# A change to a kernel

A Trainium2 kernel in raw Bass. Each change is traced through the code before it is run; then its result is given, and at the end why.

## The inputs

From the reference program:

~~~python
D_MODEL = 1024
BATCH = 1
SEQ = 512
DEPTH = 2
DEC_BATCH = 8
DEC_SEQ = 4
PAST_LEN = 2048
PAGE_SIZE = 128
N_EVEN = (DEPTH + 1) // 2
N_ODD = DEPTH // 2
CONV_K = 3
EPS = 1e-6
A_WIDTH = D_MODEL // 2
B_HEADS = 8
B_KV_HEADS = 2
B_GROUP = B_HEADS // B_KV_HEADS
B_HEAD_DIM = (D_MODEL // 2) // B_HEADS
WINDOW = 128
AB_SPLITS = [A_WIDTH, 2 * A_WIDTH, 3 * A_WIDTH, 3 * A_WIDTH + B_HEADS * B_HEAD_DIM,
             3 * A_WIDTH + (B_HEADS + B_KV_HEADS) * B_HEAD_DIM]
D_IN_AB = 3 * A_WIDTH + (B_HEADS + 2 * B_KV_HEADS) * B_HEAD_DIM
D_MIX_AB = A_WIDTH + B_HEADS * B_HEAD_DIM
C_HEADS = 8
C_DK = 128
C_DV = D_MODEL // C_HEADS
C_DK_T = C_HEADS * C_DK
C_DV_T = C_HEADS * C_DV
D_IN_C = 2 * C_DK_T + 2 * C_DV_T
HGRN_CHUNK = 64
D_FF = ((8 * D_MODEL // 3 + 255) // 256) * 256
kernel_name = 'hybrid_shortconv_swa_hgrn2_convffn_step'
_drawn_inputs = setup_inputs
def setup_inputs(seed: int = 0) -> dict:
    key = jax.random.key(seed)
    ks = jax.random.split(key, 24)
    f32 = jnp.float32
    def nrm(k, shape, scale=1.0):
        return scale * jax.random.normal(k, shape, f32)
    win_buf = min(WINDOW, PAST_LEN)
    return {
        'x_prompt': nrm(ks[0], (BATCH, SEQ, D_MODEL)),
        'x_sample': nrm(ks[1], (DEC_BATCH, DEC_SEQ, D_MODEL)),
        'state_conv_a': nrm(ks[2], (N_EVEN, DEC_BATCH, CONV_K - 1, A_WIDTH)),
        'cache_swa_k': nrm(ks[3], (N_EVEN, DEC_BATCH, win_buf, B_KV_HEADS, B_HEAD_DIM)),
        'cache_swa_v': nrm(ks[4], (N_EVEN, DEC_BATCH, win_buf, B_KV_HEADS, B_HEAD_DIM)),
        'state_hgrn': nrm(ks[5], (N_ODD, DEC_BATCH, C_HEADS, C_DK, C_DV), 0.3),
        'state_ffn_conv': nrm(ks[6], (DEPTH, DEC_BATCH, CONV_K - 1, D_FF), 0.5),
        'norm_mix_pre': 1.0 + nrm(ks[7], (DEPTH, D_MODEL), 0.02),
        'norm_mix_post': 1.0 + nrm(ks[8], (DEPTH, D_MODEL), 0.02),
        'norm_ffn_pre': 1.0 + nrm(ks[9], (DEPTH, D_MODEL), 0.02),
        'norm_ffn_post': 1.0 + nrm(ks[10], (DEPTH, D_MODEL), 0.02),
        'w_in_ab': nrm(ks[11], (N_EVEN, D_MODEL, D_IN_AB), D_MODEL ** -0.5),
        'conv_a_w': nrm(ks[12], (N_EVEN, CONV_K, A_WIDTH), CONV_K ** -0.5),
        'attn_sinks': nrm(ks[13], (N_EVEN, B_HEADS)),
        'w_out_ab': nrm(ks[14], (N_EVEN, D_MIX_AB, D_MODEL), D_MIX_AB ** -0.5),
        'w_in_c': nrm(ks[15], (N_ODD, D_MODEL, D_IN_C), D_MODEL ** -0.5),
        'hgrn_lb_logits': nrm(ks[16], (DEPTH, C_DK_T)),
        'hgrn_norm_g': 1.0 + nrm(ks[17], (N_ODD, C_DV), 0.02),
        'w_out_c': nrm(ks[18], (N_ODD, C_DV_T, D_MODEL), C_DV_T ** -0.5),
        'w_ffn_up': nrm(ks[19], (DEPTH, D_MODEL, 2 * D_FF), D_MODEL ** -0.5),
        'ffn_conv_w': nrm(ks[20], (DEPTH, CONV_K, D_FF), CONV_K ** -0.5),
        'w_ffn_down': nrm(ks[21], (DEPTH, D_FF, D_MODEL), D_FF ** -0.5),
    }
def setup_inputs(seed=0):
    import zlib
    import numpy as np
    out = dict(_drawn_inputs(seed))
    spreads = {}
    factors = {'norm_ffn_post': 2.914, 'hgrn_norm_g': 5.283}
    for name, (base, spread) in spreads.items():
        noise = np.random.default_rng([zlib.crc32(name.encode()), seed]).standard_normal(out[name].shape)
        drawn = base * np.exp(spread * noise) if base else spread * noise
        out[name] = __import__('jax').numpy.asarray(drawn.astype(out[name].dtype))
    for name, factor in factors.items():
        out[name] = (out[name] * factor).astype(out[name].dtype)
    return out
~~~

## The kernel

This version passes the check below. Parts that the changes do not touch are left out, as marked.

~~~python
from contextlib import ExitStack
import numpy as np
import concourse.bass as bass
from concourse import mybir
F32 = mybir.dt.float32
F32R = mybir.dt.float32r
I32 = mybir.dt.int32
ALU = mybir.AluOpType
ACT = mybir.ActivationFunctionType
AX_X = mybir.AxisListType.X
P = 128
D = 1024
TP, NB, TS = 512, 8, 4
T = TP + NB * TS
H = T // 2
KD = D // P
A_W = 512
CA = A_W // P
WIN = 128
NBLK = TP // WIN
HD = 64
GRP = 4
DFF = 2816
# ... lines 24 to 32 stand in the diff
PHASES = [("in_ab", 18, 8), ("out_ab", 8, 8), ("up0", 2 * KF, 8), ("down0", 2 * KD, KFH),
          ("in_c", 4 * HEADS, 8), ("out_c", 8, 8), ("up1", 2 * KF, 8), ("down1", 2 * KD, KFH)]
# ... lines 35 to 44 left out
V_LB = V_CONVF + 2 * 3 * KF
V_NG = V_LB + 16
V_SINK = V_NG + 1
V_SINKS = V_SINK + 8
NV = V_SINKS + 1
# ... lines 50 to 52 left out
def half_of(m):
    n, h = divmod(m, 2)
    kt = [k for name, u, k in PHASES if UNIT0[name] <= n < UNIT0[name] + u][0]
# ... lines 56 to 62 left out
def slot_of(n):
# ... lines 64 to 67 left out
        if n - UNIT0[name] in (2, 3):
            return (8, 4)[n - UNIT0[name] - 2]
# ... lines 70 to 75 stand in the diff
    def mark(self, ins):
        ins.then_inc(self.sem, 1)
# ... lines 78 to 80 left out
def shape_tables():
    slopes = np.exp2(-8.0 * np.arange(1, 9, dtype=np.float32) / 8)
    q, k = np.arange(P)[:, None], np.arange(2 * WIN)[None]
    dist = q + WIN - k
    ok = (dist >= 0) & (dist < WIN)
    bias = np.where(ok[:, None], -slopes[None, :, None] * dist[:, None], NEG).astype(np.float32)
    row = np.arange(P)
    g, j, t = row // 16 % 2, row // 4 % 4, row % 4
# ... lines 89 to 95 stand in the diff
    masks = np.stack(masks, 1).astype(np.int32)
    s, t = np.arange(NB * TS)[:, None], np.arange(NB * TS)[None]
    mask_s = ((s // TS == t // TS) & (s <= t)).astype(np.int32)
    own = (np.arange(3 * NB * TS)[:, None] % (NB * TS) // TS == np.arange(NB)[None]).astype(np.float32)
    own = np.repeat(own[:, :, None], P, 2)
    keep = np.ones((P, T), np.float32)
    keep[:, 0:TP:CH] = 0
    keep[:, TP::TS] = 0
    return {"c_ident": np.eye(P, dtype=np.float32), "c_bias": bias, "c_bias_s": bias_s,
            "c_masks": masks, "c_mask_s": mask_s, "c_own": own, "c_keep": keep}
def build(nc, dram):
    ctx = ExitStack()
    def sb(name, shape, dt=F32, at=ctx):
        return at.enter_context(nc.sbuf_tensor(name, shape, dt))
    def bank(name):
        return ctx.enter_context(nc.psum_tensor(name, [P, 512], F32))
    def sem(name):
        return ctx.enter_context(nc.semaphore(name))
    with ctx:
        x = sb("x", [P, KD, T])
        rstd = sb("rstd", [P, T])
        S = [sb(f"scratch{i}", [P, T]) for i in range(4)]
        vec = sb("vec", [P, NV])
# ... lines 119 to 122 left out
        ident = sb("ident", [P, P])
# ... lines 124 to 134 left out
        with ExitStack() as at:
# ... lines 136 to 143 left out
            with ExitStack() as a:
# ... lines 145 to 170 left out
                with ExitStack() as b:
                    Gk, G, qn, vv, gn, sg, eG, kd, qG, E1, E2 = [
# ... lines 173 to 185 stand in the diff
                    Snew = sb("Snew", [P, NB, P], F32, b)
                    vbd = sb("vbd", [3 * NB * TS, NB, P], F32R, b)
                    own = sb("own", [3 * NB * TS, NB, P], F32, b)
                    masks = sb("masks", [P, 1 + len(SPANS), CH], I32, b)
                    mask_s = sb("mask_s", [NB * TS, NB * TS], I32, b)
                    keep = sb("keep", [P, T], F32, b)
            with ExitStack() as a:
# ... lines 193 to 199 stand in the diff
        half_done = sem("half_done")
        cols_done = sem("cols_done")
# ... lines 202 to 245 left out
        C = {n: sem(n) for n in names}
# ... lines 247 to 258 left out
        def later(ap, span):
            return ap.rearrange("p (n a s) -> p n a s", a=2, s=span)[:, :, 1, :]
        R0, R1, R2 = [slice(i * NB * TS, (i + 1) * NB * TS) for i in range(3)]
# ... lines 262 to 266 left out
        block = ctx.enter_context(nc.Block())
        @block.sync
        def _(sp_q):
# ... lines 270 to 276 left out
            sp_q.dma_start(vec[:], dram["vec"]).then_inc(vec_in, 16)
            for name, units, kt_ in PHASES:
                if name == "in_ab":
                    for u in range(units):
# ... lines 281 to 283 left out
                        if u == 3:
                            sp_q.dma_start(ident[:], dram["c_ident"]).then_inc(const_in, 16)
# ... lines 286 to 316 left out
        def _(pe):
            def half(m, off, out, moving, kt_base, start, stop, tile_waits=None, ks=None, signal=1, ts=(0, 1), done=None):
# ... lines 319 to 322 left out
                for k in ks or range(kts):
# ... lines 324 to 328 left out
                    for q, (w, mv) in enumerate(passes):
                        for t in ts:
                            mm = pe.matmul(acc[out][:, t, 0:H], w[slot][:, wc], mv[:, kk_, t * H:(t + 1) * H],
# ... lines 332 to 418 left out
            def values_transposed(part):
# ... lines 420 to 423 left out
                else:
# ... lines 425 to 427 left out
                    for b in range(4):
                        c = TP + (b0 + b) * TS
                        mm = pe.transpose(A[4 - part][0:TS, b * P:(b + 1) * P], v_sb[:, c:c + TS], ident[:])
                mm.then_inc(vT_done, 1)
            def sample_scores():
# ... lines 433 to 435 left out
                for b in range(NB):
                    r = 32 * (b % 4)
                    mm = pe.matmul(A[b // 4][r:r + 32, 0:WIN + TS], qbd[:, b, :], kc[:, b, :], start=True, stop=True)
                mm.then_inc(s_done, 1)
            def sample_probs_transposed():
                pe.wait_ge(p_ready, 1)
                pe.wait_ge(vT_copied, 3)
                for c in range(2):
                    pe.transpose(A[2][:, c * P:(c + 1) * P], pr_s[:, c, 0:WIN], ident[:])
                    mm = pe.transpose(A[3][0:TS, c * P:(c + 1) * P], pr_s[:, c, WIN:WIN + TS], ident[:])
                mm.then_inc(pT_done, 1)
            def sample_out():
                pe.wait_ge(pT_copied, 2)
                for v, p, new in ((vc, pT_s, False), (vnew, pT_n, True)):
                    for b in range(NB):
                        for i in range(4):
                            rows, g = slice(32 * i, 32 * i + 32), 16 * (i // 2)
                            at, r = 32 * b + g, 32 * (b % 4) + g
                            mm = pe.matmul(A[2][rows, at:at + 16], v[:, b, rows], p[:, b // 4, r:r + 16],
                                           start=not new and b == 0, stop=new, skip_group_check=True)
                mm.then_inc(o_done, 1)
            def scores(s):
# ... lines 458 to 460 left out
                for j in range(2):
                    for g in range(2):
                        rows = slice(64 * g, 64 * g + 64)
                        mm = pe.matmul(A[g][:, j * 256 + lo_k:j * 256 + 256],
                                       q_sb[rows, 2 * pair + j, n * WIN:(n + 1) * WIN],
                                       k_sb[rows, (n - 1) * WIN + lo_k:(n + 1) * WIN], start=True, stop=True)
                mm.then_inc(s_done, 1)
            def probs_transposed(s):
# ... lines 469 to 472 left out
                for c in range(1 if s < 2 else 0, 2):
                    for j in range(GRP):
                        mm = pe.transpose(A[2 + c][:, j * P:(j + 1) * P], pr[s % 2][:, j, c * WIN:(c + 1) * WIN], ident[:])
                mm.then_inc(pT_done, 1)
            def attention_out(s):
# ... lines 478 to 480 left out
                for c in range(first, 2):
                    for g in range(2):
                        rows = slice(64 * g, 64 * g + 64)
                        mm = pe.matmul(A[2][rows, 0:256], vtok[:, n - 1 + c, rows], pT[:, c, 256 * g:256 * g + 256],
                                       start=c == first, stop=c == 1)
                mm.then_inc(o_done, 1)
# ... lines 487 to 524 left out
            def ffn(layer):
# ... lines 526 to 554 left out
                    down(i, False)
                down(KD // 2 - 1, False)
# ... lines 557 to 583 stand in the diff
                    if t == 0:
                        pe.wait_ge(C["diag_ready"], prev + 1)
                        pe.wait_ge(C["diag_exp"], 2 * prev + 2)
                        pe.wait_ge(C["kdT_copied"], prev + 1)
                        levels(prev, 0)
                        pe.wait_ge(C["v_hi"], prev + 1)
# ... lines 590 to 607 stand in the diff
                        for z in range(2):
                            pe.matmul(A[z][:, :], kt_s[:], vbd[:, 4 * z:4 * z + 4, :], start=True, stop=True
                                      ).then_inc(C["us_done"], 1)
# ... lines 611 to 626 stand in the diff
                    if t == 4:
                        pe.wait_ge(C["snew_ready"], 2 * prev + 2)
                        pe.wait_ge(C["osq_ready"], prev + 1)
                        pe.matmul(A[0][:, 0:H], ones[:], S[2][:, 0:H], start=True, stop=True)
# ... lines 631 to 649 stand in the diff
                    pe.wait_ge(evac, TILE0["in_c"] + u - 1 + 4 * hd)
                    for e in range(2):
                        if prev is None and (u, e) == (2, 0):
# ... lines 653 to 676 left out
        def _(act):
            step = Steps(act_step)
            def split(m, off):
# ... lines 680 to 691 left out
                cols, to = slice(kt0 * P, (kt0 + kts) * P), half_at(slot, h_)
                act.copy(w_hi[slot][:, to:to + kts * P], raw[n % 4][:, cols]).then_inc(hi_ready, 1)
# ... lines 694 to 729 left out
            def sums_out(pre, t):
                act.wait_ge(sq_summed, 2 * pre - 1 + t)
                act.copy(S[2][:, cols(t)], A[2 + t][:, 0:H]).then_inc(sums_taken, 1)
# ... lines 733 to 736 left out
            for k in range(KD):
                act.wait_ge(x_in[k], 16)
                c = gain_col(MIX_PRE, 0) + k
                act.activation(h_hi[:, k, :], x[:, k, :], ACT.Copy, scale=vec[:, c:c + 1]).then_inc(h_hi_ready, 1)
# ... lines 741 to 775 left out
            def normalise(s):
                act.wait_ge(p_sum, 2 * s + 4)
                w = slice(WIN, 2 * WIN) if s < 2 else slice(0, 2 * WIN)
                for j in range(GRP):
                    i_ = act.activation(pr[s % 2][:, j, w], pr[s % 2][:, j, w], ACT.Copy,
# ... lines 781 to 894 left out
            def after_down(post, gain=None, name=None):
# ... lines 896 to 915 left out
                for k in range(KD):
# ... lines 917 to 922 left out
                    if k < 4:
                        to, table = ((keep, "c_keep"), (masks, "c_masks"), (mask_s, "c_mask_s"), (own, "c_own"))[k]
                        act.dma_start(to[:], dram[table]).then_inc(const_c, 16)
                    if k == 5:
                        act.dma_start(S0[:], dram["state0"][0, :, :, :]).then_inc(state0_in, 16)
# ... lines 928 to 932 left out
            def ffn(layer):
                name = f"up{layer}"
                def up(i, s_off, first=False):
                    for u in range(2):
                        pair = CA + KF * layer + u + 2 * i
                        for t in range(4):
# ... lines 939 to 953 left out
                            if t == 3:
# ... lines 955 to 958 left out
                                act.copy(g_hi[:, u + 2 * i, :], S[3][:]).then_inc(g_hi_ready, 1)
# ... lines 960 to 982 left out
            STEPS_C = 7
            def hgrn_tick(t, prev, cur):
                if prev is not None:
                    if t == 0:
                        act.wait_ge(C["gn_ready"], prev + 1)
                        step.mark(act.activation(sg[:], sg[:], ACT.Exp, scale=-1.0))
                        step.wait(act)
                        step.mark(act.activation(sg[:], sg[:], ACT.Ln, bias=1.0))
                        step.wait(act)
# ... lines 992 to 999 stand in the diff
                    if t == 4:
# ... lines 1001 to 1008 left out
                        act.dma_start(dram["o_sp"][prev, :, :], Sst[:, NCH - 1, :]).then_inc(state_out, 16)
                if cur is not None:
                    if t == 1:
# ... lines 1012 to 1014 left out
                        step.mark(act.activation(S[1][:], S[1][:], ACT.Ln, bias=1.0))
# ... lines 1016 to 1032 stand in the diff
                        act.wait_ge(C["ff_ready"], cur + 1)
                        act.activation(S[1][:], Gk[:], ACT.Ln).then_inc(C["lf_ready"], 1)
                    if t == 3:
                        act.wait_ge(C["G_ready"], cur + 1)
# ... lines 1037 to 1047 stand in the diff
                if cur is not None:
                    if t == 4:
# ... lines 1050 to 1058 stand in the diff
                    if t == 7:
                        act.wait_ge(state0_in, 16 * cur + 16)
                        act.wait_ge(C["eG_ready"], cur + 1)
                        if prev is not None:
                            act.wait_ge(state_out, 32 * prev + 32)
                        for b in range(NB):
                            last = TP + (b + 1) * TS - 1
# ... lines 1066 to 1071 stand in the diff
                        step.mark(act.copy(v_hi_s[:], A[2][R0, 0:P]))
                        step.wait(act)
                        act.copy(v3_s[R2, :], v_hi_s[:])
                        act.copy(v3_s[R0, :], v_hi_s[:]).then_inc(C["v_hi"], 1)
            def head(hd, prev, s_off):
                for t in range(8):
                    for q in halves_at(t, prev is None):
# ... lines 1079 to 1083 left out
            base = step.n
# ... lines 1085 to 1096 left out
        def _(dve):
            step = Steps(dve_step)
            def split(m, off):
# ... lines 1100 to 1105 left out
                cols, to = slice(kt0 * P, (kt0 + kts) * P), slice(half_at(slot, h_), half_at(slot, h_) + kts * P)
                dve.tensor_tensor(w_lo[slot][:, to], raw[n % 4][:, cols], w_hi[slot][:, to], ALU.subtract
                                  ).then_inc(lo_ready, 1)
            def col(c, k):
# ... lines 1110 to 1115 left out
            def conv(src, w0, w1, count, sample_count):
# ... lines 1117 to 1124 left out
                dve.scalar_tensor_tensor(ys, sp[:, :, 0:TS], w0, ys, ALU.mult, ALU.add).then_inc(conv_done, 1)
            def square_added(k):
                dve.wait_ge(sq_ready, k + 1)
                if k == 1:
                    dve.tensor_tensor(S[2][:], S[0][:], S[1][:], ALU.add).then_inc(sq_added, 2)
                else:
                    dve.wait_ge(sq_added, k)
                    dve.tensor_tensor(S[2][:], S[2][:], S[k % 2][:], ALU.add).then_inc(sq_added, 1)
# ... lines 1133 to 1319 left out
            def after_down(post, layer, u_done, name=None):
# ... lines 1321 to 1323 left out
                if pre == 4:
                    for t in range(2):
                        dve.wait_ge(rstd_ready, 2 * post + 1 + t)
                        scaled(0, t)
                        for k in range(KD):
                            at = step.n
# ... lines 1330 to 1353 left out
            def ffn(layer):
                name = f"up{layer}"
                def first_unit(t):
                    pair = CA + KF * layer
                    if t == 1:
# ... lines 1359 to 1361 left out
                        dve.tensor_tensor(S[0][:], S[0][:], rstd[:], ALU.mult).then_inc(rescaled, 1)
                        dve.wait_ge(rescaled, RESCALED[name] + 1)
                    else:
                        dve.wait_ge(gate_ready, pair + CA + 1)
                        dve.tensor_tensor(S[3][:], S[3][:], S[2][:], ALU.mult).then_inc(rescaled, 1)
                        dve.wait_ge(g_hi_ready, pair + 1)
                        dve.tensor_tensor(g_lo[:, 0, :], S[3][:], g_hi[:, 0, :], ALU.subtract).then_inc(g_ready, 1)
                def up(i, s_off, first=False):
                    for u in range(2):
# ... lines 1371 to 1373 left out
                        for t in range(4):
# ... lines 1375 to 1379 left out
                            if t == 1:
                                dve.wait_ge(half_done, 2 * UNIT0[name] + 4 * u + 2 + 8 * i)
                                dve.wait_ge(sp_ready, pair)
                                dve.tensor_tensor(tok2(S[0][:]), acc_v[0], tok2(rstd[:]), ALU.mult).then_inc(evac, 1)
                            if t == 2:
                                conv(S[0], col(w, j), col(w + KF, j), pair, pair)
                            if t == 3:
                                dve.wait_ge(half_done, 2 * UNIT0[name] + 4 * u + 4 + 8 * i)
                                dve.wait_ge(gate_ready, pair + CA + 1)
                                dve.tensor_tensor(tok2(S[3][:]), acc_v[1], tok2(S[2][:]), ALU.mult).then_inc(evac, 1)
# ... lines 1390 to 1392 left out
                base = step.n
                up(0, 0, True)
                per = step.n - base
                base = step.n
# ... lines 1397 to 1418 left out
            def level_ops(l, cur):
                v, g, gk = [z.rearrange("p (n a s) -> p n a s", a=2, s=SPANS[l]) for z in (lev[l][:], G[:, 0:TP], Gk[:, 0:TP])]
                mid = g[:, :, 0, SPANS[l] - 1:SPANS[l]].broadcast_to([P, TP // (2 * SPANS[l]), SPANS[l]])
# ... lines 1422 to 1428 stand in the diff
                dve.wait_ge(C["u_done"], prev + 1)
                step.mark(dve.tensor_copy(Sst[:, 0, :], A[0][:, 0:P]))
                for c in range(1, NCH):
# ... lines 1432 to 1438 stand in the diff
            def state_added(prev):
                dve.wait_ge(C["s0_scaled"], prev + 1)
                for z in range(2):
                    dve.wait_ge(C["us_done"], 2 * prev + 1 + z)
                    half_b = slice(4 * z, 4 * z + 4)
                    dve.tensor_tensor(Snew[:, half_b, :], Snew[:, half_b, :],
                                      A[z][:].rearrange("p (a b) -> p a b", a=4), ALU.add).then_inc(C["snew_ready"], 1)
            def kd_ops(cur):
                dve.wait_ge(C["G_ready"], cur + 1)
                step.mark(dve.tensor_tensor(Gk[:], G[:], S[0][:], ALU.add))
# ... lines 1449 to 1455 left out
            def diag_ops(cur):
                gs_ = sample(G[:, TP:T])
                g8 = G[:, 0:TP].rearrange("p (c s) -> p c s", s=8)
                for to, of in ((E1, G), (E2, Gk)):
                    dve.tensor_tensor(to[:, 0:TP].rearrange("p (c s) -> p c s", s=8),
                                      of[:, 0:TP].rearrange("p (c s) -> p c s", s=8),
                                      g8[:, :, 3:4].broadcast_to([P, TP // 8, 8]), ALU.subtract)
                    i_ = dve.tensor_tensor(sample(to[:, TP:T]), sample(of[:, TP:T]),
                                           gs_[:, :, 1:2].broadcast_to([P, NB, TS]), ALU.subtract)
                i_.then_inc(C["diag_diff"], 1)
            def kdT_lo(cur):
                dve.wait_ge(C["kdT_hi"], cur + 1)
                dve.tensor_tensor(kt_s[R2, :], A[1][R0, 0:P], kt_s[R0, :], ALU.subtract).then_inc(C["kdT_copied"], 1)
# ... lines 1469 to 1491 stand in the diff
                out = (S[0], qn, vv, gn)[u]
                if isinstance(cur, int) and cur == 0 and t == 1:
                    first_pair("in_c", (S[0][:], qn[:]))
                    dve.wait_ge(rstd_ready, 10)
                    dve.tensor_tensor(S[0][:], S[0][:], rstd[:], ALU.mult).then_inc(rescaled, 1)
                    dve.wait_ge(rescaled, RESCALED["in_c"] + 1)
                else:
# ... lines 1499 to 1501 left out
                    dve.tensor_tensor(tok2(out[:]), acc_v[u % 2], tok2(rstd[:]), ALU.mult).then_inc(evac, 1)
                if t == 1:
                    dve.wait_ge(evac, tile("in_c", 0) + 4 * cur)
                    dve.tensor_scalar(S[0][:], S[0][:], -80.0, None, ALU.max).then_inc(C["fl_ready"], 1)
                    if isinstance(cur, int) and cur == 0:
                        dve.tensor_tensor(qn[:], qn[:], rstd[:], ALU.mult).then_inc(rescaled, 1)
                        dve.wait_ge(rescaled, RESCALED["in_c"] + 2)
                if t == 7:
                    dve.wait_ge(evac, tile("in_c", 3) + 4 * cur)
                    dve.tensor_scalar(sg[:], gn[:], -80.0, None, ALU.max).then_inc(C["gn_ready"], 1)
            def hgrn_tick(t, prev, cur):
# ... lines 1513 to 1519 stand in the diff
                    if t == 1:
                        dve.wait_ge(C["v_lo"], prev + 1)
# ... lines 1522 to 1535 stand in the diff
                        dve.wait_ge(C["og_ready"], prev + 1)
# ... lines 1537 to 1543 stand in the diff
                if prev is not None and t == 3:
                    if cur is not None:
# ... lines 1546 to 1549 left out
                if cur is None:
                    return
                if t == 2:
# ... lines 1553 to 1566 left out
                    dve.tensor_tensor_scan(G[:], keep[:], S[1][:], 0.0, ALU.mult, ALU.add).then_inc(C["G_ready"], 1)
                if prev is None and t == 3:
                    kd_ops(cur)
                    diag_ops(cur)
                if t == 4:
                    level_ops(0, cur)
                    level_ops(1, cur)
# ... lines 1574 to 1590 stand in the diff
                    if t == 3 and prev is not None:
                        state_added(prev)
                    if t % 2 and not (first and t == 3):
                        head_out(t, hd)
                    if t == 7 and prev is not None:
                        dve.wait_ge(state_out, 32 * prev + 32)
                    for q in halves_at(t, prev is None):
                        if not (first and t == 1):
# ... lines 1599 to 1605 stand in the diff
            step.n = base + STEPS_C * (HEADS - 2)
            head(HEADS - 1, HEADS - 2, 8 * (HEADS - 1))
            assert step.n == base + STEPS_C * (HEADS - 1), step.n - base
# ... lines 1609 to 1613 left out
        @block.gpsimd
        def _(pool):
# ... lines 1616 to 1619 left out
            def add_squares(norm):
# ... lines 1621 to 1624 left out
                pool.tensor_tensor(S[2][:], S[0][:], S[1][:], ALU.add).then_inc(sq_added, 2)
                for t in range(2 if norm % 4 == 1 else 1):
                    q = cols(t) if norm % 4 == 1 else slice(0, T)
                    for k in range(2, KD - 1):
                        pool.wait_ge(sq_ready, SQ0[i] + 1 + k + (KD - 3) * t)
                        pool.wait_ge(sq_added, AD0[i] + k + (KD - 3) * t)
                        pool.tensor_tensor(S[2][:, q], S[2][:, q], S[k % 2][:, q], ALU.add).then_inc(sq_added, 1)
# ... lines 1632 to 1653 left out
            def normalise(s):
                pool.wait_ge(p_sum, 2 * s + 4)
                z = sm_s[:, 5, :].rearrange("p (c a) -> p c a", a=1).broadcast_to([P, 2, WIN + TS])
                pool.tensor_tensor(pr_s[:], pr_s[:], z, ALU.mult).then_inc(p_ready, 1)
            for m in range(12, 36):
                c, r = divmod(m - 12, 6)
                if r == 1:
                    pool.wait_ge(evac, tile("in_ab", 6 + 3 * c))
                    pool.tensor_tensor(S[0][:], S[0][:], rstd[:], ALU.mult).then_inc(gate_ready, 1)
                if r == 3:
                    conv_side(S[3], lambda: st_a[:, c, :, :], lambda: tail_a[:, c, :], c, tile("in_ab", 7 + 3 * c))
                if r == 4:
                    pool.wait_ge(conv_done, c + 1)
                    pool.tensor_tensor(S[1][:], S[1][:], rstd[:], ALU.mult).then_inc(gate_ready, 1)
# ... lines 1668 to 1670 left out
            def ffn(layer):
                base = step.n
                def gate(j, ready, count):
# ... lines 1674 to 1676 left out
                    pool.tensor_tensor(S[2][:], S[2][:], rstd[:], ALU.mult).then_inc(gate_ready, 1)
# ... lines 1678 to 1690 left out
            def hgrn(prev, cur):
                if prev is not None:
                    pool.wait_ge(C["sg_ready"], prev + 1)
                    pool.tensor_tensor(sg[:], sg[:], gn[:], ALU.mult).then_inc(C["gs_ready"], 1)
# ... lines 1695 to 1718 left out
def _layouts(a):
    f = {k: np.asarray(v) for k, v in a.items()}
    xt = np.concatenate([f["x_prompt"][0], f["x_sample"].reshape(NB * TS, D)], 0).T
    def units(w, cols, kt=8):
# ... lines 1723 to 1733 left out
    rows = np.concatenate([A_W + p for p in pair] + [np.arange(A_W)])
# ... lines 1735 to 1784 left out
~~~

## The check

Each version is built for the chip and then run in the instruction-level simulator with its race detector on. The run must end, and the outputs must be finite and agree with the reference within bounds. A version can fail by a data race, a semaphore race, a deadlock, NaN or inf, wrong values, a read of memory that it has not written, or a refusal by the build. The simulator fills memory that was never written with NaN and refuses most reads of bytes that still belong to an earlier tile.

## Change 1, to the kernel above

~~~diff
--- before.py
+++ after.py
@@ -24,9 +24,10 @@
 KF = DFF // P
 KFH = KF // 2
 HEADS = 8
-CH = 128
+CH = 64
 NCH = TP // CH
-SPANS = (64, 32, 16, 8)
+SPANS = (32, 16, 8)
+LEVELS = len(SPANS)
 EPS = 1e-6
 F_FLOOR = 2e-9
 NEG = -1e30
@@ -70,6 +71,10 @@
     return n % 2
 def half_at(slot, h):
     return h * (HALF if slot < 2 else 4 * P)
+def chunks(ap):
+    return ap.rearrange("p (n a s) -> p n a s", a=2, s=CH)
+def out_chunks(banks):
+    return banks[:, :, 0:TP // 2].rearrange("p a (n s) -> p n a s", s=CH)
 class Steps:
     def __init__(self, sem):
         self.sem, self.n = sem, 0
@@ -89,7 +94,7 @@
     dist = t[:, None] + WIN - np.arange(WIN + TS)[None]
     ok = (dist >= 0) & (dist < WIN)
     bias_s = np.where(ok, -slopes[4 * g + j][:, None] * dist, NEG).astype(np.float32)
-    s, t = np.arange(CH)[:, None], np.arange(CH)[None]
+    s, t = np.arange(P)[:, None] % CH, np.arange(CH)[None]
     masks = [(s // 8 == t // 8) & (s <= t)]
     for h in SPANS:
         masks.append((s // (2 * h) == t // (2 * h)) & (s % (2 * h) < h) & (t % (2 * h) >= h))
@@ -173,13 +178,13 @@
                         sb(f"c_{n}", [P, T], F32, b)
                         for n in ("Gk", "G", "qn", "vv", "gn", "sg", "eG", "kd", "qG", "E1", "E2")]
                     lev = [sb(f"lev{i}", [P, TP], F32, b) for i in range(len(SPANS))]
-                    AT = sb("AT", [P, TP], F32, b)
+                    AT = sb("AT", [P, TP // 2], F32, b)
                     AT_s = sb("AT_s", [NB * TS, NB * TS], F32, b)
                     Sst = sb("Sst", [P, NCH, P], F32, b)
-                    vt = sb("vt", [P, NCH, P], F32, b)
+                    vt = sb("vt", [P, NBLK, P], F32, b)
                     vt_s = sb("vt_s", [NB * TS, P], F32, b)
                     v_hi_s = sb("v_hi_s", [NB * TS, P], F32R, b)
-                    kt = sb("kt", [P, NCH, P], F32, b)
+                    kt = sb("kt", [P, NBLK, P], F32, b)
                     kt_s = sb("kt_s", [3 * NB * TS, P], F32R, b)
                     v3_s = sb("v3_s", [3 * NB * TS, P], F32, b)
                     S0 = sb("S0", [P, NB, P], F32, b)
@@ -193,7 +198,9 @@
                 g_hi = sb("g_hi", [P, KF, T], F32R, a)
                 g_lo = sb("g_lo", [P, KF, T], F32R, a)
         acc = [ctx.enter_context(nc.psum_tensor(f"acc{i}", [P, 2, 512], F32)) for i in range(2)]
-        A = [bank(f"aux{i}") for i in range(4)]
+        A = [bank(f"aux{i}") for i in range(2)]
+        A23 = ctx.enter_context(nc.psum_tensor("aux23", [P, 2, 512], F32))
+        A += [A23[:, 0, :], A23[:, 1, :]]
         raw_ready = [sem(f"raw_ready{i}") for i in range(4)]
         hi_ready = sem("hi_ready")
         lo_ready = sem("lo_ready")
@@ -557,27 +564,23 @@
                 if layer == 1:
                     stats(norm + 1, 1)
             ffn(0)
+            def of_chunk(c):
+                return slice(CH * (c % 2), CH * (c % 2) + CH)
             def levels(hd, which):
-                b = (1, 2, 3, 0, 1)[which]
-                lhs, rhs = (E2, E1) if which == 0 else (lev[which - 1], lev[which - 1])
-                for c in range(NCH):
-                    cs = slice(c * CH, (c + 1) * CH)
-                    if which == 1:
-                        mm = pe.matmul(A[b][64 * (c % 2):64 * (c % 2) + 64, 64 * (c // 2):64 * (c // 2) + 64],
-                                       lhs[:, c * CH:c * CH + 64], lhs[:, c * CH + 64:(c + 1) * CH], start=True, stop=True)
-                    elif which == 2:
-                        for n in range(2):
-                            at, col = 32 * (2 * n + c % 2), c * CH + 64 * n
-                            mm = pe.matmul(A[b][at:at + 32, 32 * (c // 2):32 * (c // 2) + 32], lhs[:, col:col + 32],
-                                           lhs[:, col + 32:col + 64], start=True, stop=True)
-                    else:
-                        for n in range(4):
-                            rows, block = slice(32 * n, 32 * n + 32), slice(c * CH + 32 * n, c * CH + 32 * n + 32)
-                            out, moving = A[b][rows, block], rhs[:, block]
-                            if which:
-                                out = A[b][rows, c * 64 + 16 * n:c * 64 + 16 * n + 16]
-                                moving = later(moving, SPANS[which - 1])
-                            mm = pe.matmul(out, lhs[:, block], moving, start=True, stop=True)
+                if which == 1:
+                    for c in range(NCH):
+                        at, col, to = 32 * (c % 4), c * CH, 64 + 32 * (c // 4)
+                        mm = pe.matmul(A[3][at:at + 32, to:to + 32], lev[0][:, col:col + 32],
+                                       lev[0][:, col + 32:col + 64], start=True, stop=True)
+                else:
+                    for n in range(TP // 32):
+                        rows, block = slice(32 * (n % 4), 32 * (n % 4) + 32), slice(32 * n, 32 * n + 32)
+                        if which == 0:
+                            to, lhs, moving = 64 * (n // 4) + 32 * (n % 2), E2[:, block], E1[:, block]
+                        else:
+                            to, lhs = P * (which - 2) + 32 * (n // 4) + 16 * (n % 2), lev[which - 1][:, block]
+                            moving = later(lhs, SPANS[which - 1])
+                        mm = pe.matmul(A[1][rows, to:to + (16 if which else 32)], lhs, moving, start=True, stop=True)
                 mm.then_inc(C["al_done"], 1)
             def hgrn_tick(t, prev, cur):
                 if prev is not None:
@@ -590,18 +593,17 @@
                         pe.matmul(A[3][0:NB * TS, 0:NB * TS], E2[:, TP:T], E1[:, TP:T], start=True, stop=True
                                   ).then_inc(C["al_done"], 1)
                         for c in range(NCH):
-                            mm = pe.matmul(A[0][:, c * P:(c + 1) * P], kt[:, c, :], vt[:, c, :], start=True, stop=True)
+                            rows, n = of_chunk(c), c // 2
+                            mm = pe.matmul(A[2 * (c % 2)][:, n * P:(n + 1) * P], kt[rows, n, :], vt[rows, n, :],
+                                           start=True, stop=True)
                         mm.then_inc(C["u_done"], 1)
                     if t == 1:
-                        pe.wait_ge(C["lev_ready"], 4 * prev + 4)
+                        pe.wait_ge(C["lev_ready"], LEVELS * prev + LEVELS)
                         pe.wait_ge(C["al_taken"], 4 * prev + 2)
-                        levels(prev, 1)
-                        levels(prev, 2)
-                    if t == 2:
+                        for which in range(1, 1 + LEVELS):
+                            levels(prev, which)
+                    if t == 3:
                         pe.wait_ge(C["st_ready"], prev + 1)
-                        levels(prev, 3)
-                        levels(prev, 4)
-                    if t == 3:
                         pe.wait_ge(C["al_copied"], prev + 1)
                         pe.wait_ge(C["al_taken"], 4 * prev + 4)
                         pe.wait_ge(C["vbd_ready"], prev + 1)
@@ -611,16 +613,20 @@
                         pe.wait_ge(C["qG_ready"], prev + 1)
                         pe.wait_ge(state0_in, 16 * prev + 16)
                         for c in range(NCH):
-                            cs = slice(c * CH, (c + 1) * CH)
-                            mm = pe.matmul(A[3][:, cs], vt[:, c, :], AT[:, cs], start=True, stop=c == 0)
-                            if c:
-                                mm = pe.matmul(A[3][:, cs], Sst[:, c - 1, :], qG[:, cs], start=False, stop=True)
-                        pe.matmul(A[2][:, 0:NB * TS], vt_s[:], AT_s[:], start=True, stop=False,
+                            rows, n = of_chunk(c), c // 2
+                            pe.matmul(A[2 + c % 2][:, n * CH:(n + 1) * CH], vt[rows, n, :], AT[rows, n * CH:(n + 1) * CH],
+                                      start=n == 0, stop=c == 0, skip_group_check=True)
+                        for c in range(1, NCH):
+                            n = c // 2
+                            pe.matmul(A[2 + c % 2][:, n * CH:(n + 1) * CH], Sst[:, c - 1, :], qG[:, c * CH:(c + 1) * CH],
+                                      start=False, stop=True, skip_group_check=True)
+                        pe.matmul(A[2][:, TP // 2:TP // 2 + NB * TS], vt_s[:], AT_s[:], start=False, stop=False,
                                   skip_group_check=True)
                         for b in range(NB):
                             for i in range(4):
                                 rows = slice(32 * i, 32 * i + 32)
-                                mm = pe.matmul(A[2][rows, b * TS:(b + 1) * TS], S0[:, b, rows],
+                                to = TP // 2 + b * TS
+                                mm = pe.matmul(A[2][rows, to:to + TS], S0[:, b, rows],
                                                qG[:, TP + b * TS:TP + (b + 1) * TS],
                                                start=False, stop=True, skip_group_check=True)
                         mm.then_inc(C["oc_done"], 1)
@@ -631,19 +637,19 @@
                         pe.matmul(A[1][:, 0:H], ones[:], S[2][:, H:T], start=True, stop=True
                                   ).then_inc(C["ostat_done"], 1)
                 if cur is not None:
-                    if t == (6 if prev is None else 5):
+                    if t == 6:
                         pe.wait_ge(C["kd_ready"], cur + 1)
                         if prev is not None:
                             pe.wait_ge(C["ors_ready"], prev + 1)
-                        for c in range(NCH):
-                            pe.transpose(A[0][:, c * P:(c + 1) * P], kd[:, c * CH:(c + 1) * CH], ident[:])
+                        for c in range(NBLK):
+                            pe.transpose(A[0][:, c * P:(c + 1) * P], kd[:, c * P:(c + 1) * P], ident[:])
                         pe.transpose(A[1][0:NB * TS, 0:P], kd[:, TP:T], ident[:]).then_inc(C["kdT_done"], 1)
                     if t == 6:
                         pe.wait_ge(evac, tile("in_c", 2) + 4 * cur)
                         if prev is not None:
                             pe.wait_ge(C["og_ready"], prev + 1)
-                        for c in range(NCH):
-                            pe.transpose(A[3][:, c * P:(c + 1) * P], vv[:, c * CH:(c + 1) * CH], ident[:])
+                        for c in range(NBLK):
+                            pe.transpose(A[3][:, c * P:(c + 1) * P], vv[:, c * P:(c + 1) * P], ident[:])
                         pe.transpose(A[2][0:NB * TS, 0:P], vv[:, TP:T], ident[:]).then_inc(C["vcT_done"], 1)
             def head(hd, prev, units):
                 for u in units:
@@ -992,8 +998,9 @@
                         act.activation(sg[:], sg[:], ACT.Exp, scale=-1.0).then_inc(C["sg_ready"], 1)
                     if t == 3:
                         act.wait_ge(C["oc_done"], prev + 1)
-                        act.activation(S[2][:, 0:TP], A[3][:], ACT.Square)
-                        act.activation(S[2][:, TP:T], A[2][:, 0:NB * TS], ACT.Square).then_inc(C["osq_ready"], 1)
+                        act.activation(chunks(S[2][:, 0:TP]), out_chunks(A23), ACT.Square)
+                        act.activation(S[2][:, TP:T], A[2][:, TP // 2:TP // 2 + NB * TS], ACT.Square
+                                       ).then_inc(C["osq_ready"], 1)
                         if cur is not None:
                             act.wait_ge(C["s0_scaled"], prev + 1)
                             act.dma_start(S0[:], dram["state0"][cur, :, :, :]).then_inc(state0_in, 16)
@@ -1016,17 +1023,12 @@
                         step.wait(act)
                         act.activation(Gk[:], S[1][:], ACT.Exp, scale=-1.0).then_inc(C["sig_ready"], 1)
                 if prev is not None and t == 1:
-                    wide_, narrow = [z[:, 0:s].rearrange("p (c s) -> p c s", c=2) for z, s in ((A[2], 128), (A[3], 64))]
-                    pairs = AT[:].rearrange("p (c r t) -> p r c t", c=2, r=2)
+                    at, al = AT[:].rearrange("p (n t) -> p n t", t=CH), A[3][:, 64:128].rearrange("p (n t) -> p n t", t=32)
                     act.wait_ge(C["al_taken"], 4 * prev + 2)
-                    act.wait_ge(C["al_done"], 6 * prev + 3)
-                    for z in range(2):
-                        act.copy(pairs[0:64, z, :, 64:128], wide_[64 * z:64 * z + 64])
-                    act.wait_ge(C["al_done"], 6 * prev + 4)
-                    for n in range(2):
-                        for z in range(2):
-                            i_ = act.copy(pairs[64 * n:64 * n + 32, z, :, 64 * n + 32:64 * n + 64],
-                                          narrow[32 * (2 * n + z):32 * (2 * n + z) + 32])
+                    act.wait_ge(C["al_done"], 5 * prev + 3)
+                    for z in range(4):
+                        to = 64 * (z % 2)
+                        i_ = act.copy(at[to:to + 32, z // 2::2, 32:64], al[32 * z:32 * z + 32])
                     i_.then_inc(C["al_copied"], 1)
                 if cur is not None:
                     if t == 2:
@@ -1037,11 +1039,6 @@
                         act.activation(eG[:], G[:], ACT.Exp).then_inc(C["eG_ready"], 1)
                         act.wait_ge(C["kd_diff"], cur + 1)
                         act.activation(kd[:], kd[:], ACT.Exp).then_inc(C["kd_ready"], 1)
-                    if t == 5:
-                        act.wait_ge(C["kdT_done"], cur + 1)
-                        act.copy(kt[:].rearrange("p a b -> p (a b)"), A[0][:])
-                        act.copy(kt_s[R1, :], A[1][R0, 0:P])
-                        act.copy(kt_s[R0, :], A[1][R0, 0:P]).then_inc(C["kdT_hi"], 1)
                 if prev is not None and t == 5:
                     act.wait_ge(C["oy_ready"], prev + 1)
                     act.copy(y_hi[:, prev, :], S[3][:]).then_inc(C["oy_hi"], 1)
@@ -1050,9 +1047,9 @@
                         act.wait_ge(C["diag_diff"], cur + 1)
                         act.activation(E1[:], E1[:], ACT.Exp).then_inc(C["diag_exp"], 1)
                         act.activation(E2[:], E2[:], ACT.Exp, scale=-1.0).then_inc(C["diag_exp"], 1)
-                    if 4 <= t <= 7:
+                    if 4 <= t < 4 + LEVELS:
                         l = t - 4
-                        act.wait_ge(C["lev_diff"], 4 * cur + l + 1)
+                        act.wait_ge(C["lev_diff"], LEVELS * cur + l + 1)
                         v = lev[l][:].rearrange("p (n a s) -> p n a s", a=2, s=SPANS[l])
                         act.activation(v[:, :, 0, :], v[:, :, 0, :], ACT.Exp, scale=-1.0)
                         act.activation(v[:, :, 1, :], v[:, :, 1, :], ACT.Exp).then_inc(C["lev_exp"], 1)
@@ -1066,6 +1063,10 @@
                             i_ = act.activation(Snew[:, b, :], S0[:, b, :], ACT.Copy, scale=eG[:, last:last + 1])
                         i_.then_inc(C["s0_scaled"], 1)
                     if t == 6:
+                        act.wait_ge(C["kdT_done"], cur + 1)
+                        act.copy(kt[:].rearrange("p a b -> p (a b)"), A[0][:])
+                        act.copy(kt_s[R1, :], A[1][R0, 0:P])
+                        act.copy(kt_s[R0, :], A[1][R0, 0:P]).then_inc(C["kdT_hi"], 1)
                         act.wait_ge(C["vcT_done"], cur + 1)
                         act.copy(vt[:].rearrange("p a b -> p (a b)"), A[3][:])
                         act.copy(vt_s[:], A[2][R0, 0:P]).then_inc(C["vcT_copied"], 1)
@@ -1422,7 +1423,7 @@
                 dve.tensor_tensor(v[:, :, 0, :], gk[:, :, 0, :], mid, ALU.subtract)
                 dve.tensor_tensor(v[:, :, 1, :], g[:, :, 1, :], mid, ALU.subtract).then_inc(C["lev_diff"], 1)
             def level_q(l, cur):
-                dve.wait_ge(C["lev_exp"], 4 * cur + l + 1)
+                dve.wait_ge(C["lev_exp"], LEVELS * cur + l + 1)
                 v, q = [z.rearrange("p (n a s) -> p n a s", a=2, s=SPANS[l]) for z in (lev[l][:], qn[:, 0:TP])]
                 dve.tensor_tensor(v[:, :, 1, :], v[:, :, 1, :], q[:, :, 1, :], ALU.mult).then_inc(C["lev_ready"], 1)
             def states(prev):
@@ -1432,7 +1433,7 @@
                     step.wait(dve)
                     i_ = dve.scalar_tensor_tensor(Sst[:, c, :], Sst[:, c - 1, :],
                                                   eG[:, (c + 1) * CH - 1:(c + 1) * CH],
-                                                  A[0][:, c * P:(c + 1) * P], ALU.mult, ALU.add)
+                                                  A[2 * (c % 2)][:, c // 2 * P:(c // 2 + 1) * P], ALU.mult, ALU.add)
                     if c < NCH - 1:
                         step.mark(i_)
                 i_.then_inc(C["st_ready"], 1)
@@ -1469,23 +1470,21 @@
             def came(b, which):
                 dve.tensor_copy(arrival[0:NB * TS, which:which + 1], A[b][0:NB * TS, 0:1])
             def take_level(prev, which):
-                b = (1, None, None, 0, 1)[which]
-                order = (0, None, None, 2, 3)[which]
-                dve.wait_ge(C["al_done"], 6 * prev + which + 1 + (which > 0))
-                if order:
+                dve.wait_ge(C["al_done"], 5 * prev + (5 if which else 1))
+                if which:
                     dve.wait_ge(C["al_copied"], prev + 1)
-                    dve.wait_ge(C["al_taken"], 4 * prev + order)
-                came(b, which)
+                    dve.wait_ge(C["al_taken"], 4 * prev + which)
+                came(1, which)
                 if which == 0:
-                    at, al = [z[:].rearrange("p (c t) -> p c t", c=NCH) for z in (AT, A[b])]
-                    mask = masks[:, 0:1, :].broadcast_to([P, NCH, CH])
+                    at, al = [z.rearrange("p (c t) -> p c t", t=CH) for z in (AT[:], A[1][:, 0:TP // 2])]
+                    mask = masks[:, 0:1, :].broadcast_to([P, NBLK, CH])
                 else:
                     span = SPANS[which - 1]
                     n = CH // (2 * span)
-                    at = later(AT[:], span).rearrange("p (c n) s -> p c n s", c=NCH)
-                    al = A[b][:, 0:TP // 2].rearrange("p (c n s) -> p c n s", c=NCH, s=span)
+                    at = later(AT[:], span).rearrange("p (c n) s -> p c n s", c=NBLK)
+                    al = A[1][:, P * (which - 2):P * (which - 1)].rearrange("p (c n s) -> p c n s", c=NBLK, s=span)
                     mask = later(masks[:, which, :], span).rearrange("p (c n) s -> p c n s", c=1)
-                    mask = mask.broadcast_to([P, NCH, n, span])
+                    mask = mask.broadcast_to([P, NBLK, n, span])
                 dve.copy_predicated(at, mask, al).then_inc(C["al_taken"], 1)
             def head_out(t, cur):
                 u = t // 2
@@ -1513,7 +1512,7 @@
                 if prev is not None:
                     if t == 0:
                         take_level(prev, 0)
-                        dve.wait_ge(C["al_done"], 6 * prev + 2)
+                        dve.wait_ge(C["al_done"], 5 * prev + 2)
                         came(3, 5)
                         dve.copy_predicated(AT_s[:], mask_s[:], A[3][0:NB * TS, 0:NB * TS]).then_inc(C["al_taken"], 1)
                         states(prev)
@@ -1522,14 +1521,14 @@
                         v3 = v3_s[:].rearrange("p (a b) -> p a b", a=1).broadcast_to([3 * NB * TS, NB, P])
                         dve.tensor_tensor(vbd[:], v3, own[:], ALU.mult).then_inc(C["vbd_ready"], 1)
                     if t == 2:
+                        take_level(prev, 2)
                         take_level(prev, 3)
-                        take_level(prev, 4)
                     if t == 4:
                         dve.wait_ge(C["osq_ready"], prev + 1)
                         dve.wait_ge(C["gs_ready"], prev + 1)
-                        dve.scalar_tensor_tensor(sg[:, 0:TP], A[3][:], vec[:, V_NG:V_NG + 1], sg[:, 0:TP],
-                                                 ALU.mult, ALU.mult)
-                        dve.scalar_tensor_tensor(sg[:, TP:T], A[2][:, 0:NB * TS], vec[:, V_NG:V_NG + 1],
+                        dve.scalar_tensor_tensor(chunks(sg[:, 0:TP]), out_chunks(A23), vec[:, V_NG:V_NG + 1],
+                                                 chunks(sg[:, 0:TP]), ALU.mult, ALU.mult)
+                        dve.scalar_tensor_tensor(sg[:, TP:T], A[2][:, TP // 2:TP // 2 + NB * TS], vec[:, V_NG:V_NG + 1],
                                                  sg[:, TP:T], ALU.mult, ALU.mult).then_inc(C["og_ready"], 1)
                     if t == 5:
                         dve.wait_ge(C["ors_ready"], prev + 1)
@@ -1537,7 +1536,6 @@
                         dve.tensor_tensor(S[3][:], S[3][:], sg[:], ALU.mult).then_inc(C["oy_ready"], 1)
                         if cur is not None:
                             level_ops(2, cur)
-                            kdT_lo(cur)
                         dve.wait_ge(C["oy_hi"], prev + 1)
                         dve.tensor_tensor(y_lo[:, prev, :], S[3][:], y_hi[:, prev, :], ALU.subtract
                                           ).then_inc(C["oy_lo"], 1)
@@ -1574,17 +1572,14 @@
                 if t == 5:
                     if prev is None:
                         level_ops(2, cur)
-                    if prev is None:
-                        kdT_lo(cur)
                     level_q(0, cur)
                 if t == 6:
-                    level_ops(3, cur)
                     level_q(1, cur)
+                    kdT_lo(cur)
                     dve.wait_ge(C["v_hi"], cur + 1)
                     dve.tensor_tensor(v3_s[R1, :], vt_s[:], v_hi_s[:], ALU.subtract).then_inc(C["v_lo"], 1)
                 if t == 7:
                     level_q(2, cur)
-                    level_q(3, cur)
             def head(hd, prev, s_off):
                 for t in range(8):
                     first = prev is None and t < 4
@@ -1599,7 +1594,7 @@
                             split(2 * UNIT0["in_c"] + q + s_off, 8 * hd if s_off == 0 else 0)
                     hgrn_tick(t, prev, hd)
             head(0, None, 0)
-            base, STEPS_C = step.n, 5
+            base, STEPS_C = step.n, 9
             with dve.Fori(1, HEADS - 1) as hd:
                 step.n = base + STEPS_C * (hd - 1)
                 head(hd, hd - 1, 0)
~~~

### Trace

1. Diff in order.
 - Constants: `CH` 128→64, `NCH` 4→8, `SPANS` three entries, `LEVELS`=3. New helpers `chunks`, `out_chunks`. Masks get P rows (`s % CH`) and 64 columns.
 - SBUF: `AT` halves to 256 columns, `vt`/`kt` keep 4 blocks, `Sst` becomes 8 blocks. PSUM: `A[2]`, `A[3]` become halves of `A23`.
 - PE: `levels` rewritten; u matmuls go to `A[0]`/`A[2]`; level ticks merge into t=1; the `st_ready` wait moves to t=3; output matmuls go to `A[2+c%2]`; kd transposes move to t=6.
 - ACT: Square reads `A23`; level-1 copies change; kt copies move t=5→6; level exps run at t=4..6.
 - DVE: `al_done` stride 6→5, `take_level` 2 and 3, `og` reads `A23`, `kdT_lo` at t=6, `STEPS_C` 9.

2. Space. `Sst` grows 2048 B per partition. `AT` loses 1024, `lev` 2048, and `masks` goes from 5·128·4=2560 to 4·64·4=1024. The sum falls. PSUM: acc 4 banks, aux0/1 2, aux23 2, total 8, as before.

3. Layout of AT. Chunk c sits at rows 64·(c%2), columns 64·(c//2). Level 0 takes 32-token blocks n=0..15: rows 32·(n%4), column 64·(n//4)+32·(n%2). n=3 is chunk 1, second half: rows 96.., column 32; AT wants 64+32 and 32. n=15: rows 96, column 224; chunk 7 wants rows 64+32, column 192+32. These match. `take_level(0)` views both as [P,4,64] with the mask broadcast to match.

4. Level 1 (span 32). Chunk c goes to `A[3]` rows 32·(c%4), columns 64+32·(c//4). ACT copies z: destination rows 64·(z%2), blocks `z//2::2`, columns 32:64. For c=6: z=2, rows 64 of `A[3]`, column 96; destination rows 0, blocks 1 and 3, second is 3=6//2. For c=5: z=1, rows 64, blocks 0,2, second is 2=5//2. Both fit. The source is viewed as [32,2,32], as is the destination.

5. Levels 2 and 3. PSUM base P·(which−2), pair stride 32, 16 per block. `take_level(2)`: `later(AT,16)` gives 8 groups, c=4, n=2, s=16; source 0:128 has 4·2·16=128. Level 3: 16 groups, n=4, s=8, 128 columns from 128. Mask index `which` is SPANS[which−1] after mask 0. Rows are modulo 64, so odd chunks on rows 64..127 use the right pattern. Unselected positions need zeros from an initialisation in left-out lines. Rows 32..63 and 96..127 of columns 0:32 within each chunk are still chosen by no mask.

6. Counters. `al_done` per head: level 0, sample, levels 1,2,3 = 5; the waits are 5·prev+1, +2, +3 (ACT), +5 (DVE). `al_taken`: level 0, sample, 2, 3 = 4; the waits are +2 (PE, ACT, level 2), +3 (level 3), +4 (PE t=3). `lev_*` have 3 per head. DVE steps: `states` marks 1+2 before, 1+6 now, so 5+4=9, which meets the assert.

7. Can banks collide at t=0 or t=1? u matmuls now write `A[2]`. Its last reader is the `v_hi_s` copy on ACT, and `pe.wait_ge(C["v_hi"], prev+1)` precedes. `A[0]` was read by the kt copy, ordered before `kdT_hi`, then `kdT_copied`, on which PE waits. At t=1 PE writes `A[3]` (sample scores taken, `al_taken` +2), then `A[1]` (level 0 taken). DVE meanwhile reads `A[0]` and `A[2]` in `states`, and ACT reads `A[3]` only after level 1. All the banks are distinct.

8. Is the moved `st_ready` wait late? `A[0]` lost its t=2 level, so the next writers are us matmuls at t=3, and `A[2]`'s is the output at t=3. Both follow the wait. us matmuls also overwrite `A[1]`, guarded by `al_taken` 4·prev+4.

9. Row tiles. K=64 products use rows 0:64 for even c and 64:128 for odd c. The u products put them in `A[0]` and `A[2]`, the outputs in `A[2]` and `A[3]`. Two row tiles in one bank would be the hazard the Trainium skill's PSUM page describes; each 64-row pair is separated. The state products use all 128 rows.

10. Accumulation bits. c=0 starts `A[2]`, c=1 starts `A[3]`, each over all 128 partitions. Could a later start clear sums? `start=n==0` is true only for these two. c=2..7 and the sample columns 256:288 find clear bits and overwrite, then the state products add. The skill's PSUM page gives exactly this idiom: one first_mm per bank, with disjoint columns. Chunk 0 has no state term, and c=7 adds `Sst[:,6]`.

11. States. `Sst[c]` uses `A[2*(c%2)]` block c//2, as u wrote: c=5 is `A[2]` block 2. The decay column is (c+1)·64−1, and `keep` resets at each 64. `kt[rows, n]` comes from a transpose of 128 tokens, so rows 64.. are odd chunks. `o_sp` takes index 7. The chunk-end expression in `kd_ops` is in left-out lines.

12. Output read. `out_chunks(A23)` is [P,4,2,64] with strides 64, 512, 1; `chunks` gives token 128n+64a+s, and chunk 2n+a lies in bank a, column 64n. ACT and DVE may read PSUM, and the skill's advanced-details page allows one instruction to read several banks. DVE has one PSUM tensor input and three free dims, the count `copy_predicated` already carries with its broadcast mask. ACT then DVE is ordered by `osq_ready`; PE rewrites `A[3]`/`A[2]` only after `og_ready`.

13. Moved kd transposes. PE t=6 waits `kd_ready` (ACT t=3) and `ors_ready`, then writes `A[0]`/`A[1]`. ACT t=6 first needs `lev_diff` 3·cur+3, given by DVE t=5 for either value of prev. It then waits `kdT_done` and copies, giving `kdT_hi`. DVE t=6 runs `level_q(1)` (exp at ACT t=5), `kdT_lo`, then the `v_hi` wait. Is there a cycle? PE t=6 needs evac of tile 2 from DVE t=5 and `og_ready` from t=4. None depends on DVE's t=6 tail, which already waited for `v_hi` from PE's t=6 transposes.

14. Reuse of kt, kt_s, lev, kd. kt's readers at PE t=0/3 precede `kdT_done` on the same queue, where matmuls complete in order. `level_ops(0,cur)` at t=4 overwrites `lev[0]` after DVE waited `al_done` 5·prev+5. The next head's kd write follows `kdT_hi`, hence `kdT_done`.

15. Weighing. No fault was found. The riskiest new access is the interleaved accumulation in `A[2]`/`A[3]`, closed by `start=n==0`. Remaining risk lies in the stepped slice `z//2::2`, the unseen AT clear and shifted overlays. The forecast is a pass.

Verdict before the run: it passes the check (chance of passing: 83 in 100).

### Result

The version was refused by the build.

~~~text
AssertionError: scalar_tensor_tensor: in0 lowers to [[1024, 128], [64, 4], [512, 2], [1, 64]], which has 3 free dimensions of more than one element; the compiler back end takes at most two besides the partition dimension (contiguous dimensions merge: slice or rearrange the operand so that they do, or issue one scalar_tensor_tensor per outer index) (the compiler back end: "ScalarTensorTensor instruction requires 2D or 3D inputs")
  line 1097, in build: @block.vector
  line 1600, in _: head(hd, hd - 1, 0)
  line 1595, in head: hgrn_tick(t, prev, hd)
  line 1529, in hgrn_tick: dve.scalar_tensor_tensor(chunks(sg[:, 0:TP]), out_chunks(A23), vec[:, V_NG:V_NG + 1],
~~~

## Trying a fix

The build refuses the `scalar_tensor_tensor` in `hgrn_tick` at t=4. Its in0 is `out_chunks(A23)`, whose pattern has partition entry [1024, 128] and three free dimensions: [64, 4] for the chunk pairs, [512, 2] for the banks and [1, 64] within a chunk. The steps 64, 512, 1 do not merge, and this instruction takes two free dimensions at most. Change 1 set this off by replacing the contiguous `A[3][:]` with the two-bank view; step 12 of the trace carried the dimension count of `copy_predicated` over to another instruction. A repair can give each instruction one bank, with the matching alternate chunks of `sg`. Splitting at the read keeps the bank layout that separates the row tiles. The other printed `scalar_tensor_tensor` on the samples has one free dimension, and so do those in `states`.

~~~diff
--- before.py
+++ after.py
@@ -1527,6 +1527,8 @@
                         dve.wait_ge(C["osq_ready"], prev + 1)
                         dve.wait_ge(C["gs_ready"], prev + 1)
-                        dve.scalar_tensor_tensor(chunks(sg[:, 0:TP]), out_chunks(A23), vec[:, V_NG:V_NG + 1],
-                                                 chunks(sg[:, 0:TP]), ALU.mult, ALU.mult)
+                        for a in range(2):
+                            dve.scalar_tensor_tensor(chunks(sg[:, 0:TP])[:, :, a, :], out_chunks(A23)[:, :, a, :],
+                                                     vec[:, V_NG:V_NG + 1], chunks(sg[:, 0:TP])[:, :, a, :],
+                                                     ALU.mult, ALU.mult)
                         dve.scalar_tensor_tensor(sg[:, TP:T], A[2][:, TP // 2:TP // 2 + NB * TS], vec[:, V_NG:V_NG + 1],
                                                  sg[:, TP:T], ALU.mult, ALU.mult).then_inc(C["og_ready"], 1)
~~~

With `a` fixed, in0 is 256 contiguous PSUM elements and `sg` is four runs of 64 at step 128, so no operand exceeds two free dimensions. The two instructions write disjoint chunks and precede the sample instruction that raises `og_ready`. Neither is marked, so `STEPS_C` stays 9. The refusal stopped the build before the simulator ran, so a hidden race or a layout slip in left-out lines remains the main risk. A pass is likely. Chance of passing: 84 in 100.

The patched version passed the check.

The patched version passed the check, and it was not run on a chip. The patch cures the fault for the check and adds no wait; it gives up only the single instruction over both banks. "The other printed `scalar_tensor_tensor` on the samples" passes over `dve.scalar_tensor_tensor(ys, sp[:, :, 0:TS], w0, ys, ...)` in `conv`. That one also works on the samples, and its view `sp[:, :, 0:TS]` keeps two dimensions besides the partition. The change left it alone.

## Why change 1 failed

The rule comes from the refusal itself: a `scalar_tensor_tensor` operand may keep two free dimensions of more than one element after contiguous ones merge. Before the change `A[3][:]` was one contiguous bank and gave a single free dimension. The `sg` operand was never at fault: `chunks(sg[:, 0:TP])` steps by 128, 64 and 1 and merges into one run of 512.

On a chip. The build refuses this version, so no program exists and nothing reaches a chip.

The trace in hindsight. Step 12 went wrong. It counted correctly, "three free dims", then closed with "the count `copy_predicated` already carries with its broadcast mask". That takes a limit from one instruction and applies it to another. The instruction that changed had taken flat operands before, `A[3][:]` and `sg[:, 0:TP]`, so its own earlier form gave no support for three.

The four-dimensional view on ACT, `act.activation(chunks(S[2][:, 0:TP]), out_chunks(A23), ACT.Square)`, stays unchanged in the patched version, which passed. The limit therefore depends on the instruction.

Step 15 ranked the accumulation in `A[2]`/`A[3]` as riskiest and did not name this operand. The patched version keeps those columns and start flags. The `z//2::2` slice and the unseen AT clear, which step 15 also listed, brought no failure either.

To carry over. When a change makes an engine operand a rearranged view, across PSUM banks or within one memory row, merge its contiguous dimensions by hand and compare the rest with the limit of that very instruction: `scalar_tensor_tensor` takes two free dimensions, and an `activation` or `copy_predicated` with three proves nothing for it.
